# A change to a kernel

A Trainium2 kernel in raw Bass. Each change is traced through the code before it is run; then its result is given, and at the end why.

## The inputs

From the reference program:

~~~python
D_MODEL = 1024
BATCH = 1
SEQ = 256
DEPTH = 2
CHUNK = 64
D_MIX = D_MODEL
GM_WIDTH = D_MIX // 2
GM_HEADS = 8
GM_HEAD_DIM = GM_WIDTH // GM_HEADS
GM_BLOCK = 128
SB_WIDTH = D_MIX - GM_WIDTH
SB_HEADS = 8
SB_HEAD_DIM = SB_WIDTH // SB_HEADS
SB_BLOCK = 128
IN_COLS = 2 * GM_WIDTH + 3 * SB_WIDTH
PEER_HEADS = 8
PEER_QUERY_DIM = 256
PEER_HALF = PEER_QUERY_DIM // 2
N_KEYS = 128
N_EXPERTS = N_KEYS * N_KEYS
PEER_TOPK = 16
PEER_BLOCK = 128
ADA_SCALE = 0.5
EPS = 1e-6
N_EVEN = (DEPTH + 1) // 2
N_ODD = DEPTH // 2
D_FF = 2816
FFN_RES = 0.5
NORM_EPS = 1e-6
POOL_WINDOWS = (2, 4, 8, 16)
N_POOL_GROUPS = 4
POOL_WIDTH = D_MODEL // 2
POOL_GROUP = POOL_WIDTH // N_POOL_GROUPS
CONV_WIDTH = D_MODEL // 2
CONV_KERNEL = 31
AB_IN = POOL_WIDTH + 2 * CONV_WIDTH
AB_OUT = POOL_WIDTH + CONV_WIDTH
N_HEADS = 16
HEAD_DIM = 64
ATTN_WIDTH = N_HEADS * HEAD_DIM
N_IDX_HEADS = 8
IDX_DIM = 64
TOPK_MAX = 256
Q_BLOCK = 128
C_IN = sum(C_SPLITS)
REL_BUCKETS = 32
REL_MAX_DIST = 128
def setup_inputs(seed=0):
    out = dict(first_inputs(seed))
    for name, value in second_inputs(seed + 1).items():
        if name != "x":
            out[name + "_2"] = value
    for name, value in third_inputs(seed + 2).items():
        if name != "x":
            out[name + "_3"] = value
    return out
def setup_inputs(seed=0):
    import zlib
    import numpy as np
    out = dict(_drawn_inputs(seed))
    spreads = {}
    factors = {'d_skip_3': 2.758}
    for name, (base, spread) in spreads.items():
        noise = np.random.default_rng([zlib.crc32(name.encode()), seed]).standard_normal(out[name].shape)
        drawn = base * np.exp(spread * noise) if base else spread * noise
        out[name] = __import__('jax').numpy.asarray(drawn.astype(out[name].dtype))
    for name, factor in factors.items():
        out[name] = (out[name] * factor).astype(out[name].dtype)
    return out
~~~

## The kernel

This version passes the check below. Parts that the changes do not touch are left out, as marked.

~~~python
from collections import namedtuple
from contextlib import ExitStack, contextmanager
import math
import numpy as np
import concourse.bass as bass
from concourse import mybir
ALU = mybir.AluOpType
ACT = mybir.ActivationFunctionType
AX = mybir.AxisListType
F32 = mybir.dt.float32
F32R = mybir.dt.float32r
I32 = mybir.dt.int32
# ... lines 13 to 19 left out
RING = 6
# ... lines 21 to 24 left out
FF_STEPS = DFF // FF_COLS
# ... lines 26 to 49 left out
def shape_constants():
    i = np.arange(P)
    eye = np.eye(P)
    before = i[:, None] < i[None, :]
    upto = i[:, None] <= i[None, :]
    strict3 = np.concatenate([before, np.ones((P, P)), before], 1)
    count = np.minimum(np.arange(SEQ)[None] + 1, np.array([2, 4, 8, 16])[:, None])
# ... lines 57 to 64 left out
    parts = {
# ... lines 66 to 76 left out
        "invcount": np.tile((1.0 / count[:, :16]).reshape(1, -1), (P, 1)),
# ... lines 78 to 93 left out
class Program:
# ... lines 95 to 102 left out
    def place(self):
# ... lines 104 to 107 left out
        self.ring = self.sb("ring", [P, RING, SLOT])
# ... lines 109 to 115 left out
        self.after = table("after")
# ... lines 117 to 137 left out
        self.banks = [[nc.alloc_semaphore(f"stage{b}_{i}") for i in range(24)] for b in range(2)]
        self.w_landed = [nc.alloc_semaphore(f"w_landed{i}") for i in range(RING)]
        self.w_used = nc.alloc_semaphore("w_used")
        self.side_landed = [nc.alloc_semaphore(f"ada_landed{i}") for i in range(SIDE_RING)]
        self.side_used = nc.alloc_semaphore("ada_used")
        self.u_landed = [nc.alloc_semaphore(f"u_landed{i}") for i in range(URING)]
        self.v_landed = [nc.alloc_semaphore(f"v_landed{i}") for i in range(VRING)]
        self.u_used = nc.alloc_semaphore("u_used")
        self.v_used = nc.alloc_semaphore("v_used")
    def col(self, name, j=0):
        for g, rows in enumerate(PARAM_GROUPS):
            at = 0
            for n, count in rows:
                if n == name:
                    return self.prm[:, g, at + j:at + count]
                at += count
        raise KeyError(name)
    def plan(self):
# ... lines 156 to 208 left out
        self.landed_at, total = [], [0] * RING
        for n, chunk in enumerate(self.chunks):
            total[n % RING] += 16 * (len(chunk[1]) if chunk[0] == "lin" else 1)
            self.landed_at.append(total[n % RING])
        self.issued = self.taken = 0
    def load_weights(self, sp, name, side=None, hold=None, ahead=RING):
        end = self.chunk_end.get(name, self.taken)
        last = min(len(self.chunks), end + ahead)
        side_last = min(self.side_end, self.side_taken + side + SIDE_RING) if side is not None else self.side_issued
        side_first, first = self.side_issued, self.issued
        for n in range(first, last):
            due = side_last if name == "ahead" else side_first + -(-(side_last - side_first) * 3 * (n - first + 1) // (2 * (last - first)))
# ... lines 221 to 223 left out
            if n >= RING:
                sp.wait_ge(self.w_used, n - RING + 1)
            slot = self.ring[:, n % RING, :]
            kind, what = self.chunks[n]
            if kind == "lin":
                for at, w, width, src in what:
                    dst = slot[:, 0:4 * width].rearrange("p (k n) -> p k n", k=4)[:, :, at:at + w]
                    sp.dma_start(dst, src).then_inc(self.w_landed[n % RING], 16)
            else:
                dst = slot.rearrange("p (k n) -> p k n", k=2)
                sp.dma_start(dst, what).then_inc(self.w_landed[n % RING], 16)
        self.load_side(sp, side_last)
        self.issued = max(first, last)
# ... lines 237 to 249 left out
    def sum_side(self, ve, count):
        for n in range(self.side_taken, self.side_taken + count):
# ... lines 252 to 260 left out
        self.side_taken += count
# ... lines 262 to 271 left out
    def place_side(self, ctx, count):
        self.side_ring = self.sb("ada_ring", [P, SIDE_RING, SIDE_COLS], ctx=ctx)
        self.side_acc = self.sb("ada_sums", [P, 6, D], ctx=ctx)
        self.side_end += count
    def take(self, pe):
        n = self.taken
        self.taken += 1
        pe.wait_ge(self.w_landed[n % RING], self.landed_at[n])
        return self.ring[:, n % RING, :]
    @contextmanager
    def stage(self, names, weights=None, side=None, hold=None):
# ... lines 283 to 285 left out
        self.base = self.taken
        names = names.split()
        assert len(names) <= len(mine)
        with nc.Block(no_gpsimd_drain=True) as block:
# ... lines 290 to 292 left out
            if weights or side is not None:
                @block.sync
                def _(sp):
                    self.load_weights(sp, weights, side, hold, 2 if hold else RING)
            yield block, namedtuple("StageSemaphores", names)(*mine[:len(names)])
    def norm_vector(self, ve, S, scale, shift, between=None):
# ... lines 299 to 302 left out
        nc.vector.drain().then_inc(S.n_ms, 1)
        if between:
            between()
        ve.wait_ge(S.n_rstd, 1)
# ... lines 307 to 309 left out
        self.evacuate_tiles(ve, nc.vector, S, 1, scale, shift)
    def norm_gpsimd(self, pool, S):
        pool.wait_ge(S.n_ms, 1)
        self.nc.gpsimd.tensor_tensor(self.rstd[:], self.ms[:], self.neghalf[:, 0:NB], ALU.pow).then_inc(S.n_rstd, 1)
    def keep_clock(self, bank, count):
        for _ in range(count):
            self.nc.tensor.matmul(self.PS[:, bank, 0:P], self.ones, self.ident, start=True, stop=True, skip_group_check=True)
    def norm_tensor(self, pe, S, src=None, lead=17, pause=4):
        nc = self.nc
        self.keep_clock(2, lead)
        for b in range(NB):
            pe.wait_ge(S.n_xn, b + 1)
            for g in range(2):
# ... lines 323 to 326 left out
                ins.then_inc(S.n_tr, 1)
        self.keep_clock(2, pause)
    def evacuate_tiles(self, eng, ops, S, odd, scale, shift, first=None):
        for b in range(NB):
            for g in (odd,):
                eng.wait_ge(S.n_tr, 2 * b + g + 1)
                for j in range(4):
# ... lines 334 to 337 left out
                    if odd:
                        if shift is None:
                            ins = ops.tensor_scalar(out, src, scale[:, k:k + 1], None, ALU.mult)
                        else:
                            ins = ops.tensor_scalar(out, src, scale[:, k:k + 1], bias, ALU.mult, ALU.add)
                    elif shift is None:
                        ins = ops.activation(out, src, ACT.Copy, scale=scale[:, k:k + 1])
                    else:
                        ins = ops.activation(out, src, ACT.Identity, bias=bias, scale=scale[:, k:k + 1])
                ins.then_inc(first if first is not None and b == 0 else S.n_hT, 1)
    def norm_scalar(self, act, S, scale, shift):
        self.evacuate_tiles(act, self.nc.scalar, S, 0, scale, shift)
    N_HT = 4
    def project(self, pe, S, jobs, actT, kts, first=0):
# ... lines 352 to 376 left out
    def split_chunks(self, last):
        return [n for n in range(self.base, last) if n - self.base not in self.plain]
    def halves_made(self, n):
        return len(self.split_chunks(n)) - self.ahead + 1
    def weights_hi(self, act, S, first, last):
        for n in range(self.base + first, self.base + last):
            i = n % self.half_slots
            act.wait_ge(self.w_landed[n % RING], self.landed_at[n])
# ... lines 385 to 387 left out
            self.nc.scalar.copy(self.w_hi_ring[:, i, :], self.ring[:, n % RING, :]).then_inc(S.w_hi, 1)
    def weights_lo(self, ve, S, first, last):
        for n in range(self.base + first, self.base + last):
            i = n % self.half_slots
            ve.wait_ge(S.w_hi, self.halves_made(n))
            self.nc.vector.tensor_tensor(self.w_lo_ring[:, i, :], self.ring[:, n % RING, :], self.w_hi_ring[:, i, :],
                                         ALU.subtract).then_inc(S.w_lo, 1)
# ... lines 395 to 400 left out
    def tokens_lo(self, ve, S, hh):
        ve.drain()
        for g in range(2):
            ve.wait_ge(S.h_hi, g + 1)
            self.nc.vector.tensor_tensor(hh[:, 4 * g:4 * g + 4, 1, :], self.hT[:, 4 * g:4 * g + 4, :], hh[:, 4 * g:4 * g + 4, 0, :],
                                         ALU.subtract).then_inc(S.h_lo, 1)
    def project_halves(self, pe, S, jobs, tok_hi, tok_lo, kts, first=0, ready=None):
        nc = self.nc
        for j, kind in enumerate(jobs, first):
# ... lines 410 to 412 left out
            for g in range(kts // 4):
                n = self.taken
                self.taken += 1
                if n >= self.base + self.ahead:
# ... lines 417 to 419 left out
                w_hi, w_lo = [ring[:, n % self.half_slots, :].rearrange("p (k n) -> p k n", k=4)
                              for ring in (self.w_hi_ring, self.w_lo_ring)]
                for kk in range(4):
                    k = 4 * g + kk
                    st, sp = k == 0, k == kts - 1
                    if kind == "T":
                        for b in range(NB):
                            out, tok = self.PS[:, pair + b, :], slice(b * P, (b + 1) * P)
                            nc.tensor.matmul(out, tok_hi[:, k, tok], w_hi[:, kk, :], start=st, stop=False, skip_group_check=True)
                            nc.tensor.matmul(out, tok_hi[:, k, tok], w_lo[:, kk, :], start=False, stop=False, skip_group_check=True)
                            ins = nc.tensor.matmul(out, tok_lo[:, k, tok], w_hi[:, kk, :], start=False, stop=sp, skip_group_check=True)
                    else:
                        for t in range(4):
                            out, col = self.PS[:, pair + t // 2, (t % 2) * SEQ:(t % 2 + 1) * SEQ], slice(t * P, (t + 1) * P)
                            nc.tensor.matmul(out, w_hi[:, kk, col], tok_hi[:, k, :], start=(st and t % 2 == 0), stop=False, skip_group_check=True)
                            nc.tensor.matmul(out, w_hi[:, kk, col], tok_lo[:, k, :], start=False, stop=False, skip_group_check=True)
                            ins = nc.tensor.matmul(out, w_lo[:, kk, col], tok_hi[:, k, :], start=False, stop=sp, skip_group_check=True)
                ins.then_inc(self.w_used, 1)
    def leave(self, eng, j, per=2):
        eng.wait_ge(self.w_used, self.base + (j + 1) * per)
    def bank(self, j, e):
        return self.PS[:, 2 * (j % 2) + e, :]
    def freed(self, S, j):
        return (S.p_free0, S.p_free1)[j % 2]
    def load_constants(self):
        nc, a = self.nc, self.a
        with ExitStack() as ctx, self.stage("rows turned turned_out") as (block, S):
            rows = self.sb("param_rows", [P, len(PARAM_GROUPS), P], ctx=ctx)
            loads = nc.alloc_semaphore("const_landed")
            dmas = [(self.cst[:], a["shape_consts"])] + [
                (self.X[:], a["x"][0].rearrange("(b p) d -> p b d", p=P))]
            for g, group in enumerate(PARAM_GROUPS):
                at = 0
                for name, count in group:
                    src = a[name]
                    flat = src.rearrange(" ".join("abc"[:len(src.shape)]) + " -> (" + " ".join("abc"[:len(src.shape)]) + ")")
                    dmas.append((rows[at:at + count, g, :], flat.rearrange("(r p) -> r p", p=P)))
                    at += count
            @block.sync
            def _(sp):
                sp.wait_ge(loads, 16 * len(dmas))
                self.load_side(sp, SIDE_RING)
            @block.vector
            def _(ve):
                nc.vector.memset(rows[:], 0.0).then_inc(S.rows, 1)
                ve.wait_ge(S.turned, 1)
                for g in range(len(PARAM_GROUPS)):
                    ins = nc.vector.tensor_copy(self.prm[:, g, :], self.PS[:, g, 0:P])
                ins.then_inc(S.turned_out, 1)
            @block.scalar
            def _(act):
                act.wait_ge(S.rows, 1)
                for dst, src in dmas:
                    act.dma_start(dst, src).then_inc(loads, 16)
                act.wait_ge(loads, 16 * len(dmas))
            @block.tensor
            def _(pe):
                pe.wait_ge(loads, 16 * len(dmas))
                for g in range(len(PARAM_GROUPS)):
                    ins = nc.tensor.transpose(self.PS[:, g, 0:P], rows[:, g, :], self.ident)
                ins.then_inc(S.turned, 1)
    def ada_start(self):
        nc = self.nc
        group = KT * SIDE_GROUP
        with self.stage("silu summed columns", "ahead", side=group) as (block, S):
            @block.scalar
            def _(act):
                nc.scalar.activation(self.cact[:], self.col("c"), ACT.Silu).then_inc(S.silu, 1)
                act.wait_ge(S.columns, 1)
                nc.scalar.copy(self.first_mod[:], self.PS[:, 0, 0:2 * KT])
            @block.vector
            def _(ve):
                ve.wait_ge(S.silu, 1)
                self.sum_side(ve, group)
                nc.vector.drain().then_inc(S.summed, 1)
            @block.tensor
            def _(pe):
                pe.wait_ge(S.summed, 1)
                self.sum_columns(self.PS[:, 0, 0:KT], 0)
                self.sum_columns(self.PS[:, 0, KT:2 * KT], 1).then_inc(S.columns, 1)
                self.keep_clock(1, 14)
# ... lines 501 to 507 stand in the diff
            hidT_lo = self.sb("hiddenT_lo", [P, 2, SEQ], F32R, ctx=ctx)
            hT_hi = self.sb("hT_hi", [P, KT, SEQ], F32R, ctx=ctx)
            hT_lo = self.sb("hT_lo", [P, KT, SEQ], F32R, ctx=ctx)
# ... lines 511 to 516 stand in the diff
            base = self.taken
            last = 3 * FF_STEPS - 1
            def landed(c, i):
                per = self.landed_at[base + c + 3 * WINDOWS] - self.landed_at[base + c] if i is not None else 0
                return self.landed_at[base + c] if i is None else i * per + self.landed_at[base + c]
            def count(n, i, per):
                return n if i is None else i * per + n
            def product(out, left, right, start, stop):
                for a_, b_ in ((0, 0), (0, 1), (1, 0)):
                    ins = nc.tensor.matmul(out, left[a_], right[b_], start=start and a_ + b_ == 0, stop=stop and a_ == 1,
                                           skip_group_check=True)
                return ins
            def ups(c):
                return c if c < 2 else 2 + (c - 2) // 3 * 2 + (c - 2) % 3
            def halves(c):
                return ring_hi[:, c % SPLIT, :], ring_lo[:, c % SPLIT, :]
            def up(pe, c, i, parity, half, head=False):
                pe.wait_ge(S.up_lo, count(ups(c) + 1, i, 2 * WINDOWS))
                parts = [x.rearrange("p (k n) -> p k n", k=4) for x in halves(c)]
                order = [(kk, b) for b in range(NB) for kk in range(4)] if head else [(kk, b) for kk in range(4) for b in range(NB)]
                for kk, b in order:
                    k, tok = 4 * half + kk, slice(b * P, (b + 1) * P)
                    if head and kk == 0:
                        pe.wait_ge(S.hT_split, 2 * half + b + 1)
                    ins = product(self.PS[:, 2 * parity + b, :], [hT_hi[:, k, tok], hT_lo[:, k, tok]],
                                  [x[:, kk, :] for x in parts], k == 0, k == KT - 1)
                ins.then_inc(self.w_used, 1)
            def turn(pe, s, i, parity):
                pe.wait_ge(S.hid_ready, count(s + 1, i, WINDOWS))
                for t in range(2):
                    for b in range(NB):
                        ins = nc.tensor.transpose(self.PS[:, 2 * parity, t * SEQ + b * P:t * SEQ + (b + 1) * P],
# ... lines 549 to 555 stand in the diff
                for t, b in order:
                    tok = slice(b * P, (b + 1) * P)
                    for h in range(2):
                        ins = product(self.PS[:, 4 + 2 * b + h, :], [hidT_hi[:, t, tok], hidT_lo[:, t, tok]],
                                      [x[:, t, h * BANK:(h + 1) * BANK] for x in parts],
                                      first and t == 0, c == last and t == 1)
                    if c == last and b == 0 and t == 1:
                        ins.then_inc(S.first_out, 1)
                ins.then_inc(self.w_used, 1)
            @block.tensor
            def _(pe):
                def window(s, i):
                    p = (s + 1) % 2
                    up(pe, 3 * s + 2, i, p, 0)
                    turn(pe, s, i, 1 - p)
                    up(pe, 3 * s + 3, i, p, 1)
                    down(pe, s, 3 * s + 4, i, first=(s == 0 and i is None))
                for g in range(2):
                    for b in range(NB):
                        for j in range(4):
                            k = 4 * g + j
                            ins = nc.tensor.transpose(self.PS[:, 4 + 2 * b + g, j * P:(j + 1) * P],
                                                      self.X[:, b, k * P:(k + 1) * P], self.ident)
                        ins.then_inc(S.n_tr, 1)
                self.keep_clock(3, 7 if layer_norm else 14)
                up(pe, 0, None, 0, 0, head=True)
                up(pe, 1, None, 0, 1, head=True)
                window(0, None)
                with pe.Fori(0, (FF_STEPS - 3) // WINDOWS) as i:
                    for u in range(WINDOWS):
                        window(1 + u, i)
                window(FF_STEPS - 2, None)
                s = FF_STEPS - 1
                turn(pe, s, None, s % 2)
                self.keep_clock(3 - 2 * (s % 2), 5)
                down(pe, s, last, None)
                self.keep_clock(0, after)
                self.taken += 3 * FF_STEPS
            @block.scalar
            def _(act):
                def hi(c, i=None):
                    act.wait_ge(self.w_landed[(base + c) % RING], landed(c, i))
# ... lines 598 to 603 stand in the diff
                    if layer_norm:
                        nc.scalar.activation(silu[:], self.PS[:, p:p + 2, 0:FF_COLS], ACT.Silu).then_inc(S.silu_done, 1)
                    else:
                        if s == 0:
                            act.wait_ge(S.n_rstd, 1)
                        for b in range(NB):
                            ins = nc.scalar.activation(silu[:, b, :], self.PS[:, p + b, 0:FF_COLS], ACT.Silu, scale=self.rstd[:, b:b + 1])
                        ins.then_inc(S.silu_done, 1)
                def hid_hi(s, i):
                    act.wait_ge(S.hid_turned, count(s + 1, i, WINDOWS))
                    nc.scalar.copy(hidT_hi[:].rearrange("p t n -> p (t n)"), self.PS[:, 2 * (s % 2), :]).then_inc(S.hid_hi, 1)
                def window(s, i):
                    silu_step(s, i, 2 if s == 0 else 3 * s + 1)
                    for c in (3 * s + 4, 3 * s + 5):
                        if c <= last:
                            hi(c, i)
                    hid_hi(s, i)
                    if 3 * s + 6 <= last:
                        hi(3 * s + 6, i)
                if layer_norm:
                    for i, v in enumerate(layer_norm):
                        act.dma_start(lnp[:, i, :], v.partition_broadcast(P)).then_inc(ln_landed, 16)
                hi(0)
                for g in range(2):
                    for b in range(NB):
                        act.wait_ge(S.n_tr, 2 * g + b + 1)
                        if layer_norm:
                            ins = nc.scalar.copy(hT_hi[:, 4 * g:4 * g + 4, b * P:(b + 1) * P],
                                                 self.PS[:, 4 + 2 * b + g, :].rearrange("p (k n) -> p k n", k=4))
                        else:
                            for j in range(4):
                                k = 4 * g + j
                                ins = nc.scalar.activation(hT_hi[:, k, b * P:(b + 1) * P], self.PS[:, 4 + 2 * b + g, j * P:(j + 1) * P],
                                                           ACT.Copy, scale=gain[:, k:k + 1])
                        ins.then_inc(S.hT_hi, 1)
                    if g == 0:
                        hi(1)
                hi(2)
                hi(3)
                window(0, None)
                with act.Fori(0, (FF_STEPS - 3) // WINDOWS) as i:
                    for u in range(WINDOWS):
                        window(1 + u, i)
                window(FF_STEPS - 2, None)
                window(FF_STEPS - 1, None)
                if layer_norm:
                    self.layer_norm_scalar(act, S)
            @block.vector
            def _(ve):
                def lo(c, i=None):
                    ve.wait_ge(S.w_hi, count(c + 1, i, 3 * WINDOWS))
                    slot = self.ring[:, (base + c) % RING, :]
                    nc.vector.tensor_tensor(halves(c)[1], slot, halves(c)[0], ALU.subtract).then_inc(S.up_lo, 1)
                def window(s, i):
                    ve.wait_ge(S.silu_done, count(s + 1, i, WINDOWS))
                    p = 2 * (s % 2)
                    if layer_norm:
                        ins = nc.vector.tensor_tensor(hid[:], silu[:], self.PS[:, p:p + 2, FF_COLS:2 * FF_COLS], ALU.mult)
                    else:
                        for b in range(NB):
                            ins = nc.vector.scalar_tensor_tensor(hid[:, b, :], self.PS[:, p + b, FF_COLS:2 * FF_COLS], self.rstd[:, b:b + 1],
                                                                 silu[:, b, :], ALU.mult, ALU.mult)
                    ins.then_inc(S.hid_ready, 1)
                    if 3 * s + 5 < last:
                        lo(3 * s + 5, i)
                    ve.wait_ge(S.hid_hi, count(s + 1, i, WINDOWS))
                    flat = "p t n -> p (t n)"
                    nc.vector.tensor_tensor(hidT_lo[:].rearrange(flat), self.PS[:, p, :], hidT_hi[:].rearrange(flat),
                                            ALU.subtract).then_inc(S.hid_lo, 1)
                    if 3 * s + 6 <= last:
                        lo(3 * s + 6, i)
                def squares(b):
                    nc.vector.tensor_tensor_reduce(self.xn[:, b, :], self.X[:, b, :], self.X[:, b, :], 1.0 / D, EPS,
                                                   ALU.mult, ALU.add, self.ms[:, b:b + 1])
                if not layer_norm:
                    squares(0)
                lo(0)
                for g in range(2):
                    for b in range(NB):
                        ve.wait_ge(S.hT_hi, 2 * g + b + 1)
                        if layer_norm:
                            tiles = slice(4 * g, 4 * g + 4), slice(b * P, (b + 1) * P)
                            ins = nc.vector.tensor_tensor(hT_lo[:, tiles[0], tiles[1]],
                                                          self.PS[:, 4 + 2 * b + g, :].rearrange("p (k n) -> p k n", k=4),
                                                          hT_hi[:, tiles[0], tiles[1]], ALU.subtract)
                        else:
                            for j in range(4):
                                k, tok = 4 * g + j, slice(b * P, (b + 1) * P)
                                ins = nc.vector.scalar_tensor_tensor(hT_lo[:, k, tok], self.PS[:, 4 + 2 * b + g, j * P:(j + 1) * P],
                                                                     gain[:, k:k + 1], hT_hi[:, k, tok], ALU.mult, ALU.subtract)
                        ins.then_inc(S.hT_split, 1)
                    if g == 0:
                        lo(1)
                if not layer_norm:
                    squares(1)
                    nc.vector.drain().then_inc(S.n_ms, 1)
                for c in range(2, 4):
                    lo(c)
                if not layer_norm:
                    ve.wait_ge(S.n_rstd, 1)
                else:
                    ve.wait_ge(S.n_tr, 4)
                    for b in range(NB):
                        nc.vector.tensor_scalar(self.X[:, b, :], self.X[:, b, :], ALPHA, None, ALU.mult)
                    nc.vector.drain()
                window(0, None)
                with ve.Fori(0, (FF_STEPS - 3) // WINDOWS) as i:
                    for u in range(WINDOWS):
                        window(1 + u, i)
                window(FF_STEPS - 2, None)
                window(FF_STEPS - 1, None)
                out = self.PS[:, 4:8, :].rearrange("p (b h) n -> p b (h n)", b=NB)
                for b in range(NB):
                    if b == 0:
                        ve.wait_ge(S.first_out, 1)
                    else:
                        ve.wait_ge(self.w_used, base + 3 * FF_STEPS)
                    nc.vector.scalar_tensor_tensor(self.X[:, b, :], out[:, b, :], 0.5, self.X[:, b, :], ALU.mult, ALU.add)
                    if layer_norm:
                        nc.vector.drain()
                        self.layer_norm_mean(ve, S, b)
                if layer_norm:
                    ve.wait_ge(ln_landed, 32)
                    for b in range(NB):
                        self.layer_norm_scale(ve, S, lnp, b)
            @block.gpsimd
            def _(pool):
                if not layer_norm:
# ... lines 732 to 740 stand in the diff
        for b in range(NB):
            eng.wait_ge(S.n_tr, 2 * b + odd + 1)
            copy(self.hT[:, 4 * odd:4 * odd + 4, b * P:(b + 1) * P],
                 self.PS[:, 4 + 2 * b + odd, :].rearrange("p (k n) -> p k n", k=4)).then_inc(S.n_hT, 1)
    def layer_norm_mean(self, ve, S, b):
        nc = self.nc
        nc.vector.reduce_sum(self.mu[:, b:b + 1], self.X[:, b, :], AX.X)
        nc.vector.drain()
        nc.vector.tensor_scalar(self.negmu[:, b:b + 1], self.mu[:, b:b + 1], -1.0 / D, None, ALU.mult)
        nc.vector.drain().then_inc(S.l_mu, 1)
    def layer_norm_scalar(self, act, S):
        for b in range(NB):
            act.wait_ge(S.l_mu, b + 1)
            self.nc.scalar.activation(self.hT[:, 4 * b:4 * b + 4, :].rearrange("p k n -> p (k n)"), self.X[:, b, :], ACT.Square,
                                      bias=self.negmu[:, b:b + 1], accum_out=self.ms[:, b:b + 1])
            self.nc.scalar.drain().then_inc(S.l_ms, 1)
    def layer_norm_gpsimd(self, pool, S):
        nc = self.nc
        for b in range(NB):
            pool.wait_ge(S.l_ms, b + 1)
            nc.gpsimd.tensor_scalar(self.mu[:, b:b + 1], self.ms[:, b:b + 1], 1.0 / D, LN_EPS, ALU.mult, ALU.add)
            nc.gpsimd.drain()
            nc.gpsimd.tensor_tensor(self.rstd[:, b:b + 1], self.mu[:, b:b + 1], self.neghalf[:, b:b + 1], ALU.pow).then_inc(S.l_rstd, 1)
    def layer_norm_scale(self, ve, S, lnp, b):
        nc = self.nc
        nc.vector.scalar_tensor_tensor(self.xn[:, b, :], self.X[:, b, :], self.negmu[:, b:b + 1], lnp[:, 0, :], ALU.add, ALU.mult)
        nc.vector.drain()
        ve.wait_ge(S.l_rstd, b + 1)
        nc.vector.scalar_tensor_tensor(self.X[:, b, :], self.xn[:, b, :], self.rstd[:, b:b + 1], lnp[:, 1, :], ALU.mult, ALU.add)
    def final_norm(self, gain, lead):
        nc = self.nc
        with ExitStack() as ctx, self.stage("ms rstd done") as (block, S):
            g = self.sb("final_gain", [P, D], ctx=ctx)
            landed = nc.alloc_semaphore("gain_landed_" + str(self.n_stage))
            @block.tensor
            def _(pe):
                self.keep_clock(0, lead)
            @block.scalar
            def _(act):
                act.dma_start(g[:], gain.partition_broadcast(P)).then_inc(landed, 16)
            @block.vector
            def _(ve):
                for b in range(NB):
                    nc.vector.tensor_tensor_reduce(self.xn[:, b, :], self.X[:, b, :], self.X[:, b, :], 1.0 / D, EPS,
                                                   ALU.mult, ALU.add, self.ms[:, b:b + 1])
                nc.vector.drain().then_inc(S.ms, 1)
                ve.wait_ge(S.rstd, 1)
                ve.wait_ge(landed, 16)
                for b in range(NB):
                    nc.vector.scalar_tensor_tensor(self.X[:, b, :], self.X[:, b, :], self.rstd[:, b:b + 1], g[:],
                                                   ALU.mult, ALU.mult)
            @block.gpsimd
            def _(pool):
                pool.wait_ge(S.ms, 1)
                nc.gpsimd.tensor_tensor(self.rstd[:], self.ms[:], self.neghalf[:, 0:NB], ALU.pow).then_inc(S.rstd, 1)
    def store(self, out):
        nc = self.nc
        stored = nc.alloc_semaphore("stored")
        with self.stage("") as (block, S):
            @block.scalar
            def _(act):
                act.dma_start(out[0].rearrange("(b p) d -> p b d", p=P), self.X[:]).then_inc(stored, 16)
                act.wait_ge(stored, 16)
    def mixer(self, l):
        nc, a = self.nc, self.a
        with ExitStack() as ctx:
            U = self.sb("gelu_u", [P, NB, HALF], ctx=ctx)
            V = self.sb("gelu_v", [P, NB, HALF], ctx=ctx)
            QT = self.sb("stick_qT", [P, 4, SEQ], ctx=ctx)
            KT_ = self.sb("stick_kT", [P, 4, SEQ], ctx=ctx)
            SV = self.sb("stick_v", [P, NB, HALF], ctx=ctx)
            Y = self.sb("mixed", [P, NB, D], ctx=ctx)
            vgain = self.sb("v_gain", [P, HALF], ctx=ctx)
            ws = self.sb("gm_w", [P, HEADS, P], ctx=ctx)
            side = nc.alloc_semaphore(f"mixer_side{l}")
            group = KT * SIDE_GROUP
            bias = self.col("ada_b")[:, 6 * KT * l:]
            with self.stage("n_ms n_rstd n_xn n_tr n_hT p_free0 p_free1", f"mix_in{l}", side=2 * group) as (block, S):
# ... lines 819 to 840 left out
                def _(ve):
# ... lines 842 to 847 left out
                    for j, dst, scale in ((2, QT, 0.125), (3, KT_, 1.0)):
                        count = left * 5 // 8 if j == 2 else left // 2
                        self.sum_side(ve, count)
                        left -= count
                        self.leave(ve, j)
                        for e in range(2):
                            nc.vector.tensor_scalar(dst[:, 2 * e:2 * e + 2, :].rearrange("p t n -> p (t n)"),
                                                    self.bank(j, e), scale, None, ALU.mult).then_inc(self.freed(S, j), 1)
# ... lines 856 to 859 left out
            with ExitStack() as inner, self.stage("scores sp keep summed expo att pv wT wT_out v_ms v_rstd v_hat gated gated_out gate_sum ada_sum",
# ... lines 861 to 931 left out
                def _(act):
                    def log_keep(h):
# ... lines 934 to 937 left out
                        nc.scalar.activation(sp[:, i, :], ab[:, i, :], ACT.Exp, scale=-1.0)
# ... lines 939 to 1021 left out
            with self.stage("n_ms n_rstd n_xn n_tr n_hT p_free0 p_free1 summed columns", f"mix_out{l}",
# ... lines 1023 to 1025 left out
                halves = Y[:].rearrange("p b (g n) -> p (b g) n", g=2)
# ... lines 1027 to 1045 left out
                def _(ve):
                    for i, name in enumerate(("out_norm_a", "out_norm_b")):
                        nc.vector.tensor_copy(gains[:, 4 * i:4 * i + 4], self.col(name)[:, 4 * l:4 * l + 4])
                    for i in range(4):
                        nc.vector.tensor_tensor_reduce(self.xn[:, i // 2, (i % 2) * HALF:(i % 2 + 1) * HALF], halves[:, i, :], halves[:, i, :], 1.0 / HALF, EPS,
                                                       ALU.mult, ALU.add, ms4[:, i:i + 1])
                    nc.vector.drain().then_inc(S.n_ms, 1)
                    ve.wait_ge(S.n_rstd, 1)
                    for i in range(4):
                        ins = nc.vector.tensor_scalar(halves[:, i, :], halves[:, i, :], rs4[:, i:i + 1], None, ALU.mult)
# ... lines 1056 to 1063 left out
                def _(pool):
                    pool.wait_ge(S.n_ms, 1)
                    nc.gpsimd.tensor_tensor(rs4[:], ms4[:], self.neghalf[:, 0:4], ALU.pow).then_inc(S.n_rstd, 1)
# ... lines 1067 to 1083 left out
    def peer(self, l):
        nc, a = self.nc, self.a
        with ExitStack() as ctx:
# ... lines 1087 to 1092 left out
            side = nc.alloc_semaphore(f"peer_side{l}")
# ... lines 1094 to 1121 left out
            def slot_landed(sem, ring, m):
                return sem[m % ring], 16 * (m // ring + 1)
# ... lines 1124 to 1152 left out
            def pairs(ve, S, p):
# ... lines 1154 to 1159 left out
                nc.vector.tensor_tensor(shifted[:, r], ts[:, r], ts[:, r, 0:1].to_broadcast([P, heads, TOPK]),
                                        ALU.subtract).then_inc(S.shifted, 1)
# ... lines 1162 to 1200 left out
            with self.stage(
                    "n_ms n_rstd n_xn n_tr n_hT0 n_hT p_free0 p_free1 back keysT keysT_out half scores score_out "
# ... lines 1203 to 1219 left out
                def _(pe):
                    def scores(j, first, last, blocks=range(NB)):
                        for b in blocks:
                            for i in range(first, last):
# ... lines 1224 to 1282 left out
                def _(act):
# ... lines 1284 to 1289 left out
                    def collect(j, first, last, count, blocks=range(NB)):
                        for i, b in enumerate(blocks):
                            act.wait_ge(S.scores, count + i + 1)
                            nc.scalar.copy(SC[:, b, LISTS * j + first:LISTS * j + last].rearrange("p i n -> p (i n)"),
                                           self.PS[:, 4 + b, first * P:last * P]).then_inc(S.score_out, 1)
# ... lines 1295 to 1318 left out
                    for p, (b, h, heads) in enumerate(work):
# ... lines 1320 to 1325 left out
                        for n in range(start[p], start[p] + TOPK * heads):
                            if n not in tail:
# ... lines 1328 to 1330 left out
                                ins = nc.scalar.activation(diag[:, r % NDIAG, :], self.ident, ACT.Copy,
                                                           scale=wts[:, column(n):column(n) + 1])
# ... lines 1333 to 1335 left out
                def _(ve):
# ... lines 1337 to 1379 left out
                    for b in range(NB):
                        nc.vector.tensor_tensor_reduce(self.xn[:, b, :], self.X[:, b, :], self.X[:, b, :], 1.0 / D, EPS,
                                                       ALU.mult, ALU.add, self.ms[:, b:b + 1])
                        nc.vector.drain().then_inc(S.n_ms, 1)
                    for b in range(NB):
                        ve.wait_ge(S.n_rstd, b + 1)
# ... lines 1386 to 1412 left out
                def _(pool):
                    def gather(n, table, rows, ring, landed):
                        m = l * slots + n
                        pool.indirect_dma_start(rows[:, m % ring, :], None, a[table].rearrange("l n d -> (l n) d"),
                                                bass.IndirectOffsetOnAxis(ap=E[:, work[item_of[n]][0], column(n):column(n) + 1], axis=0)
                                                ).then_inc(landed[m % ring], 16)
# ... lines 1419 to 1434 left out
                    for b in range(NB):
                        pool.wait_ge(S.n_ms, b + 1)
                        nc.gpsimd.tensor_tensor(self.rstd[:, b:b + 1], self.ms[:, b:b + 1], self.neghalf[:, b:b + 1], ALU.pow).then_inc(S.n_rstd, 1)
# ... lines 1438 to 1445 left out
    def pool_conv(self):
        nc, a = self.nc, self.a
        PAD = KERN - 1
        with ExitStack() as ctx:
# ... lines 1450 to 1457 left out
            side = nc.alloc_semaphore("pool_w_landed")
            gain = self.col("mix_norm_2")[:, 0:KT]
            self.place_halves(ctx, 2)
            with ExitStack() as inner, self.stage(
                    "n_ms n_rstd n_xn n_tr n_hT p_free0 p_free1 w_hi w_lo h_hi h_lo sig", "ab_in") as (block, S):
# ... lines 1463 to 1498 left out
            with self.stage("diag conv_pe pool_in pool_mm pool_out mean_mm centred var_mm c_var c_rstd c_diag c_spread zn conv_out sq w_hi w_lo y_pool y_hi y_conv") as (block, S):
# ... lines 1500 to 1511 left out
                def _(act):
                    n = 0
                    for c in (2, 3):
                        for j in range(KERN):
                            if n >= NDIAG:
                                act.wait_ge(S.conv_pe, n - NDIAG + 1)
                            nc.scalar.activation(diag[:, n % NDIAG, :], self.ident, ACT.Copy, scale=taps[:, j, c:c + 1]).then_inc(S.diag, 1)
# ... lines 1519 to 1526 left out
                    for c in range(4):
                        nc.scalar.activation(YT[:, 4 + c, :], conv[:, c, :], ACT.Silu, bias=b[:, c:c + 1], scale=g[:, c:c + 1])
# ... lines 1529 to 1567 left out
                def _(ve):
# ... lines 1569 to 1581 left out
                    for g, s in enumerate((s2, s4, s2, s4)):
                        ins = nc.vector.tensor_tensor(diff[:, g, :], s[:, g, 16:W], u[:, g, 16:W], ALU.subtract)
# ... lines 1584 to 1594 left out
                    scale = self.col("pool_scale_2")
                    for g in range(4):
                        nc.vector.tensor_scalar(YT[:, g, :], self.PS[:, 2 + g // 2, (g % 2) * SEQ:(g % 2 + 1) * SEQ],
                                                scale[:, g:g + 1], None, ALU.mult)
# ... lines 1599 to 1602 left out
                    nc.vector.tensor_tensor(conv[:], conv[:], row[:].unsqueeze(1).to_broadcast([P, 4, SEQ]), ALU.subtract)
# ... lines 1604 to 1614 left out
                    for i, c in enumerate((slice(0, 4), slice(4, 6), slice(6, 8))):
                        ve.wait_ge(S.y_hi, i + 1)
                        nc.vector.tensor_tensor(YT_lo[:, c, :], YT[:, c, :], YT_hi[:, c, :], ALU.subtract)
# ... lines 1618 to 1624 left out
    def output_projection(self, name, YT_hi, YT_lo, ahead):
        self.ahead = ahead
        with self.stage("p_free0 p_free1 w_hi w_lo", name) as (block, S):
# ... lines 1628 to 1637 left out
    def attention(self, block, S, ctx, heads, dh, QT, KT_, V, mask, bias, YT_hi, YT_lo):
# ... lines 1639 to 1691 left out
        def _(ve):
# ... lines 1693 to 1710 left out
            def out_lo(h):
                ve.wait_ge(S.a_hi, h + 1)
                nc.vector.tensor_tensor(YT_lo[rows(h), h // per, :], self.PS[rows(h), 4 + h % 2, 0:SEQ], YT_hi[rows(h), h // per, :],
                                        ALU.subtract).then_inc(S.a_out, 1)
# ... lines 1715 to 1750 left out
    def sparse_attention(self):
# ... lines 1752 to 1754 left out
        with ExitStack() as ctx:
# ... lines 1756 to 1766 left out
            side = nc.alloc_semaphore("dsa_side")
# ... lines 1768 to 1770 left out
            with ExitStack() as inner, self.stage(
                    "n_ms n_rstd n_xn n_tr n_hT p_free0 p_free1 w_hi w_lo h_hi h_lo rb rb_out index relu used", "c_in") as (block, S):
# ... lines 1773 to 1776 left out
                halves = hh[:, :, 0, :], hh[:, :, 1, :], KT
                @block.tensor
                def _(pe):
# ... lines 1780 to 1783 left out
                    self.project_halves(pe, S, ["F"], *halves, ready=S.h_lo)
# ... lines 1785 to 1795 left out
                    self.project_halves(pe, S, ["F"], *halves, first=2)
# ... lines 1797 to 1804 left out
                    self.project_halves(pe, S, ["F"] * 3 + ["T"] * 2, *halves, first=3)
# ... lines 1806 to 1838 left out
                def _(ve):
# ... lines 1840 to 1896 left out
                    nc.vector.tensor_scalar(mask[:], mask[:], 1.0, -NEG, ALU.subtract, ALU.mult)
# ... lines 1898 to 1914 left out
    def turn_plain(self, pe, S, src):
        for b in range(NB):
            for g in range(2):
# ... lines 1918 to 1921 left out
                ins.then_inc(S.n_tr, 1)
# ... lines 1923 to 1932 left out
    def mamba(self, ctx, YS, QT, hh):
        nc, a = self.nc, self.a
        XS = self.sb("ssm_x", [P, NB, SSM_D], ctx=ctx)
        with ExitStack() as scan:
# ... lines 1937 to 1940 left out
            side = nc.alloc_semaphore("ssm_rows_landed")
# ... lines 1942 to 1945 left out
            with ExitStack() as inner, self.stage(
                    "n_tr n_hT p_free0 p_free1 raw conv silu dt1 dt2 aexp turned turned_out h_hi", "ssm_in") as (block, S):
# ... lines 1948 to 1972 left out
                def _(act):
# ... lines 1974 to 1982 left out
                    nc.scalar.activation(dta[:], dta[:], ACT.Exp, scale=-1.0)
# ... lines 1984 to 2015 left out
                def _(ve):
# ... lines 2017 to 2040 left out
                    for i in range(8):
# ... lines 2042 to 2054 left out
                        if i == 2:
                            ve.wait_ge(S.h_hi, 1)
                            nc.vector.tensor_tensor(hh[:, :, 1, :], self.hT[:], hh[:, :, 0, :], ALU.subtract)
            with ExitStack() as inner, self.stage(
# ... lines 2059 to 2122 left out
                def _(act):
                    def operands(n):
# ... lines 2125 to 2127 left out
                        for r in range(SSM_R // 2, SSM_R):
                            h = SSM_R * g + r
                            ins = nc.scalar.activation(lhs[:, n % 2, r, :], self.after, ACT.Copy, scale=DA[:, c, h:h + 1])
# ... lines 2131 to 2180 left out
        with ExitStack() as inner, self.stage("p_free0 p_free1 w_hi w_lo z z_used g_ms g_rstd g_y turned scaled out_hi out_lo", "ssm_z") as (block, S):
# ... lines 2182 to 2230 left out
            def _(ve):
# ... lines 2232 to 2257 left out
                for i in range(8):
# ... lines 2259 to 2262 left out
                    nc.vector.tensor_tensor(YT_lo[:, k, tok], yw[:, i % 2, :].rearrange("p (k n) -> p k n", k=4), YT_hi[:, k, tok],
                                            ALU.subtract).then_inc(S.out_lo, 1)
# ... lines 2265 to 2270 left out
        with self.stage("p_free0 p_free1 w_hi w_lo", "ssm_out") as (block, S):
# ... lines 2272 to 2286 left out
    def moba(self, ctx, YS, QT, hh):
# ... lines 2288 to 2293 left out
        side = nc.alloc_semaphore("moba_side")
        self.place_halves(ctx, 2)
        with ExitStack() as inner:
            KT_ = self.sb("moba_kT", [P, KT, SEQ], ctx=inner)
            V = self.sb("moba_v", [P, NB, D], ctx=inner)
            with self.stage("p_free0 p_free1 w_hi w_lo", "att_in") as (block, S):
# ... lines 2300 to 2325 left out
        with self.stage("p_free0 p_free1 w_hi w_lo pre sig", "att_out") as (block, S):
# ... lines 2327 to 2367 left out
        with self.stage("n_tr h_hi h_lo p_free0 p_free1 w_hi w_lo l_mu l_ms l_rstd", "mix3_out") as (block, S):
            @block.tensor
            def _(pe):
                for g in range(2):
                    for b in range(NB):
# ... lines 2373 to 2375 left out
                        ins.then_inc(S.n_tr, 1)
# ... lines 2377 to 2381 left out
            def _(act):
                for i in range(4):
                    g, b = i // 2, i % 2
                    act.wait_ge(S.n_tr, i + 1)
# ... lines 2386 to 2390 left out
            def _(ve):
                for b in range(NB):
                    nc.vector.tensor_scalar(self.X[:, b, :], self.X[:, b, :], ALPHA, None, ALU.mult)
                for i in range(4):
# ... lines 2395 to 2397 left out
                    nc.vector.tensor_tensor(hh[:, tiles[0], 1, tiles[1]], self.PS[:, 4 + 2 * b + g, :].rearrange("p (k n) -> p k n", k=4),
                                            hh[:, tiles[0], 0, tiles[1]], ALU.subtract).then_inc(S.h_lo, 1)
# ... lines 2400 to 2452 left out
~~~

## The check

Each version is built for the chip and then run in the instruction-level simulator with its race detector on. The run must end, and the outputs must be finite and agree with the reference within bounds. A version can fail by a data race, a semaphore race, a deadlock, NaN or inf, wrong values, a read of memory that it has not written, or a refusal by the build. The simulator fills memory that was never written with NaN and refuses most reads of bytes that still belong to an earlier tile. The race detector takes semaphore waits and drains, with what follows from them, as order. Queue order serves between TensorE's matmuls and transposes, except in the row-tile case below; on another engine it does not order a compute instruction's write after an earlier compute instruction's read, whatever the distance. It also counts as data races, when nothing orders them, two engines on one PSUM bank and 32-partition quadrant, reads included; two matmuls from different row tiles of one tiling mode into one bank and quadrant; and two Pool instructions in which different Q7 cores both read or both write the same 16 partitions, the cores being counted from each operand's start partition. A wait on an engine's compute instruction covers its earlier compute instructions. Most reads of SBUF or PSUM bytes last written under another tensor's name are refused, padding included.

## Change 1, to the kernel above

~~~diff
--- before.py
+++ after.py
@@ -501,7 +501,7 @@
     def ffn(self, name, gain=None, layer_norm=None, after=4):
         nc = self.nc
         with ExitStack() as ctx, self.stage(
-                "n_ms n_rstd n_tr hT_hi hT_split w_hi up_lo down_lo silu_done hid_ready hid_turned hid_hi hid_lo first_out l_mu l_ms l_rstd", name) as (block, S):
+                "n_ms n_rstd n_tr hT_hi hT_split w_hi up_lo down_neg silu_done hid_ready hid_turned hid_hi hid_lo first_out l_mu l_ms l_rstd", name) as (block, S):
             silu = self.sb("silu_gate", [P, NB, FF_COLS], ctx=ctx)
             hid = self.sb("hidden", [P, NB, FF_COLS], ctx=ctx)
             hidT_hi = self.sb("hiddenT_hi", [P, 2, SEQ], F32R, ctx=ctx)
@@ -511,6 +511,7 @@
             ring_hi = self.sb("ring_hi", [P, SPLIT, SLOT], F32R, ctx=ctx)
             ring_lo = self.sb("ring_lo", [P, SPLIT, SLOT], F32R, ctx=ctx)
             WINDOWS = 4
+            down_even, down_odd = (nc.alloc_semaphore(f"down_lo_{parity}_{name}") for parity in ("even", "odd"))
             if layer_norm:
                 lnp = self.sb("ln_params", [P, 2, D], ctx=ctx)
                 ln_landed = nc.alloc_semaphore("ln_landed_" + name)
@@ -549,7 +550,7 @@
                                                   hid[:, b, t * P:(t + 1) * P], self.ident)
                 ins.then_inc(S.hid_turned, 1)
             def down(pe, s, c, i, first=False):
-                pe.wait_ge(S.down_lo, count(s + 1, i, WINDOWS))
+                pe.wait_ge(down_odd if s % 2 else down_even, count(16 * (s // 2 + 1), i, 8 * WINDOWS))
                 pe.wait_ge(S.hid_lo, count(s + 1, i, WINDOWS))
                 parts = [x.rearrange("p (t n) -> p t n", t=2) for x in halves(c)]
                 order = [(t, b) for b in range(NB) for t in range(2)] if c == last else [(t, b) for t in range(2) for b in range(NB)]
@@ -598,6 +599,8 @@
                     if c >= SPLIT:
                         act.wait_ge(self.w_used, count(base + c - SPLIT + 1, i, 3 * WINDOWS))
                     nc.scalar.copy(halves(c)[0], self.ring[:, (base + c) % RING, :]).then_inc(S.w_hi, 1)
+                    if c == last or c > 2 and c % 3 == 1:
+                        nc.scalar.activation(halves(c)[1], self.ring[:, (base + c) % RING, :], ACT.Copy, scale=-1.0).then_inc(S.down_neg, 1)
                 def silu_step(s, i, used):
                     act.wait_ge(self.w_used, count(base + used, i, 3 * WINDOWS))
                     p = 2 * (s % 2)
@@ -732,9 +735,9 @@
                     self.norm_gpsimd(pool, S)
                 for s in range(FF_STEPS):
                     c = min(3 * s + 4, last)
-                    pool.wait_ge(S.w_hi, c + 1)
-                    nc.gpsimd.tensor_tensor(halves(c)[1], self.ring[:, (base + c) % RING, :], halves(c)[0],
-                                            ALU.subtract).then_inc(S.down_lo, 1)
+                    pool.wait_ge(S.down_neg, s + 1)
+                    nc.gpsimd.dma_start(halves(c)[1], self.ring[:, (base + c) % RING, :], accum_op=ALU.add).then_inc(
+                        down_odd if s % 2 else down_even, 16)
                 if layer_norm:
                     self.layer_norm_gpsimd(pool, S)
     def copy_tiles(self, eng, copy, S, odd):
~~~

### Trace

1. Hunks in order.
- Stage names: `down_lo` becomes `down_neg`. The list still has 17 names, against 24 semaphores in a bank.
- Two fresh semaphores per call, `down_even` and `down_odd`.
- `down(pe, ...)` waits on one of them, in units of 16.
- Act's `hi(c)` gains a second activation for down chunks, writing `halves(c)[1]`, a slot of `ring_lo`.
- Pool: the subtract becomes an accumulating DMA from `self.ring` into `halves(c)[1]`, +16 on the semaphore of its parity. Its wait moves from `w_hi` to `down_neg`.

2. Arithmetic. Before: lo = ring - hi, written as F32R. Now Act writes `ACT.Copy, scale=-1.0` of the ring, and the DMA adds the ring. `hi` is the same copy without the sign, into the same F32R type; rounding that is symmetric in sign gives -hi. The sum is then ring - hi, written to an F32R tensor. The value stands.

3. Is the DMA legal? The source appears to be F32 (the default of `self.sb`), and the destination is F32R. The Trainium skill's DMA page ties accumulate and cast during a DMA to SWDGE, that is to GpSimd, and says that a float32r destination casts. `nc.gpsimd.dma_start(... accum_op=ALU.add)` is on that queue. The skill names no ban on combining the two, which leaves some doubt. Size: the down chunk is `slot.rearrange("p (k n) -> p k n", k=2)` with n up to D = 1024, so SLOT is 2048 elements, exactly the 2048 elements that page gives as the CCE maximum. Both sides are SBUF with 128 partitions in dim 0, and each element is named once.

4. Which chunks get a negated half? DFF is 2816 and the step is 256 columns (hid is transposed as two 128 tiles), so FF_STEPS = 11 and last = 32. Pool takes `min(3 * s + 4, last)`: 4, 7, ..., 31, then 32. Act's test is `c == last or c > 2 and c % 3 == 1`: 4, 7, ..., 31 and 32; chunk 1 is excluded by c > 2. In the loop, windows s = 1..4 have the Python values c = 7..18, whose remainders hold on the second trip because a trip is 12 chunks. Two trips cover s = 1..8. Window 9 issues `hi(31)` and `hi(32)`; window 10 issues none. Increments: 1 + 8 + 2 = 11, meeting `pool.wait_ge(S.down_neg, s + 1)` up to 11. Vector's `if 3 * s + 5 < last` skips 32, so it does not overwrite that half.

5. PE thresholds: `count(16 * (s // 2 + 1), i, 8 * WINDOWS)`. s = 0: even 16. Trip 0: s = 1 odd 16, s = 2 even 32, s = 3 odd 32, s = 4 even 48. Trip 1 adds 32: s = 5 odd 48, s = 6 even 64, s = 7 odd 64, s = 8 even 80. Then s = 9 odd 80, s = 10 even 96. Pool's cumulative totals are the same: six even DMAs reach 96, five odd ones 80. Two windows of each parity per trip make 32, so the stride is right.

6. Act's new write against earlier users of that slot. The slot was last read by the matmuls of chunk c - SPLIT. In `hi`, `act.wait_ge(self.w_used, count(base + c - SPLIT + 1, ...))` precedes both writes, and the matmul's `ins.then_inc(self.w_used, 1)` fires on completion. Vector's earlier `lo`, or the earlier DMA, into the slot was waited for by PE before those matmuls. Ordered by that line.

7. Act's write against the DMA's read and write of the same bytes: the increment sits on the new activation, and Pool waits for it before issuing. DMA against PE: the full 16 are awaited. Does PE still know that hi is finished? `down` waits for the DMA, Pool waited for `down_neg`, and a wait on Act's instruction covers the earlier copy. So the removed `w_hi` wait on Pool leaves nothing open.

8. DMA against later writers. Reloading ring slot n % 6 needs `sp.wait_ge(self.w_used, n - RING + 1)`, which PE gives only after the DMA wait; that covers Act's second ring read too. The next writer of the lo slot is Act or Vector at c + SPLIT: Act waits for `w_used` c + 1, and Vector waits for that chunk's `w_hi`, which Act raises afterwards. Both follow PE's use.

9. Can two DMAs share a semaphore in flight? The Trainium skill's DMA page warns that a later DMA's early increments can then fill an earlier wait. Take s and s + 2. Down s is the (3s + 5)th use. Window s + 2 of Act opens with `silu_step(s, i, ... 3 * s + 1)`, which for s + 2 is 3s + 7, past it. So the negated half for s + 2 does not exist until DMA s has been consumed.

10. The tail breaks that pattern: the half for s = 10 (chunk 32) is made in window 9, where `silu_step` waits only for 28 uses, while down 8 is use 29. What remains is `hi(32)`'s wait for 33 - SPLIT uses. With SPLIT at most 4 it is 29 or more, which closes it; with 6, DMA 10 could post on `down_even` while PE still waits there for 80. SPLIT's line is left out. The slot index is static in a loop of 12 chunks per trip, so SPLIT divides 12. Act prepares exactly chunks 0 to 3 before window 0, which fits 4. The page shows no more.

11. Deadlock? Act's added instruction has no wait of its own. Pool's loop follows the chunks in Act's order. DMA s needs only `hi(3s + 4)`, made before `hid_hi(s)`; for SPLIT of 3 or 4 the `w_used` counts wanted (`hi(3s + 5)`: 3s + 6 - SPLIT) are below the 3s + 4 uses PE reaches before down s. At s = 10, `hi(32)` wants at most 30, and PE has 31 before down 9. No cycle appears.

12. Remaining places. `no_gpsimd_drain=True` skips a Pool drain at the end, but PE awaited all 11 DMAs. `layer_norm_gpsimd` uses none of their bytes. The new semaphores carry `name`, as do chunk ends, and start unused; two more per call fit as far as the printed allocations show. No buffer grows. A DVE two-port operation can delay descriptor writing, which costs time only.

13. Weighing. No certain fault was met. The riskiest new access is the accumulating DMA into `halves(c)[1]`, closed by `pool.wait_ge(S.down_neg, s + 1)` before it and by PE's parity wait after it. Left open are the tail on `down_even` if SPLIT exceeds 4, which would be a semaphore race, and a possible refusal of accumulate into F32R. The forecast is a pass.

Verdict before the run: it passes the check (chance of passing: 73 in 100).

### Result

The version passed the check. It also gave the right result on a Trainium2 chip.

## Why change 1 passed

A near version failed with a semaphore race:

~~~text
SemaphoreRace: Pool (I-12833) increments semaphore 132:stage1_8 from 16 to 32 and is not ordered after PE (I-11998)'s wait for it >= 16, which can be met by Pool (I-12831) (incremented it to 16) and also by this update: on hardware the wait may pass after either.
~~~

From that version to this one:

~~~diff
--- before.py
+++ after.py
@@ -502,5 +502,5 @@
         nc = self.nc
         with ExitStack() as ctx, self.stage(
-                "n_ms n_rstd n_tr hT_hi hT_split w_hi up_lo down_neg down_lo silu_done hid_ready hid_turned hid_hi hid_lo first_out l_mu l_ms l_rstd", name) as (block, S):
+                "n_ms n_rstd n_tr hT_hi hT_split w_hi up_lo down_neg silu_done hid_ready hid_turned hid_hi hid_lo first_out l_mu l_ms l_rstd", name) as (block, S):
             silu = self.sb("silu_gate", [P, NB, FF_COLS], ctx=ctx)
             hid = self.sb("hidden", [P, NB, FF_COLS], ctx=ctx)
@@ -512,4 +512,5 @@
             ring_lo = self.sb("ring_lo", [P, SPLIT, SLOT], F32R, ctx=ctx)
             WINDOWS = 4
+            down_even, down_odd = (nc.alloc_semaphore(f"down_lo_{parity}_{name}") for parity in ("even", "odd"))
             if layer_norm:
                 lnp = self.sb("ln_params", [P, 2, D], ctx=ctx)
@@ -550,5 +551,5 @@
                 ins.then_inc(S.hid_turned, 1)
             def down(pe, s, c, i, first=False):
-                pe.wait_ge(S.down_lo, count(16 * (s + 1), i, 16 * WINDOWS))
+                pe.wait_ge(down_odd if s % 2 else down_even, count(16 * (s // 2 + 1), i, 8 * WINDOWS))
                 pe.wait_ge(S.hid_lo, count(s + 1, i, WINDOWS))
                 parts = [x.rearrange("p (t n) -> p t n", t=2) for x in halves(c)]
@@ -736,5 +737,6 @@
                     c = min(3 * s + 4, last)
                     pool.wait_ge(S.down_neg, s + 1)
-                    nc.gpsimd.dma_start(halves(c)[1], self.ring[:, (base + c) % RING, :], accum_op=ALU.add).then_inc(S.down_lo, 16)
+                    nc.gpsimd.dma_start(halves(c)[1], self.ring[:, (base + c) % RING, :], accum_op=ALU.add).then_inc(
+                        down_odd if s % 2 else down_even, 16)
                 if layer_norm:
                     self.layer_norm_gpsimd(pool, S)
~~~

The easiest place to break is the completion count of the accumulating DMA. The rule comes from the message and the DMA page alike: a wait must not be reachable by an increment that it does not count, unless that increment is ordered after the wait or after the increments that it counts.

In the near version every step adds 16 to `S.down_lo`, the ninth stage name, hence `stage1_8`. PE's `>= 16` is down 0's wait. Step 1's DMA needs only `down_neg` 2, made at `hi(7)`; window 1 of Act opens after 4 uses, and `hi(7)` itself waits for 8 - SPLIT, which is 4 where SPLIT is 4, while down 0 is use 5. So the increment from 16 to 32 is not ordered after that wait; the message says this of Pool I-12833 and PE I-11998. Nor is it ordered after the increment to 16, since Pool does not wait for step 0's DMA before it issues step 1's.

Here `down_odd if s % 2 else down_even` puts neighbouring steps on different semaphores. The next DMA of one parity is s + 2. Its half is made after `silu_step` waits for `3 * s + 1`, which is 3s + 7 counted from s, and down s is use 3s + 5. At the tail, chunk 32 is made a window early, after a wait for only 28; `hi(32)`'s own wait for `c - SPLIT + 1` must then cover use 29, which needs SPLIT of at most 4. SPLIT's line is not printed. The near version's race needs at least 4, since with 3 `hi(7)` would wait for use 5, and the clean run needs at most 4.

The trace in hindsight. The forecast was right, and for the right cause. Step 9 decided it: two DMAs on one semaphore, closed by 3s + 7 against 3s + 5. That is also the near version's fault one step apart, 4 uses against use 5. Step 10 found the one exception, chunk 32.

Recounted: 11 increments of `down_neg`, even total 96, odd total 80, 32 per trip of each parity, 29 uses at down 8.

Step 10 rested on the left-out SPLIT and inferred 4; the clean run settles that the tail is ordered. The run also settles step 3's doubt, accumulation into F32R on the Pool queue, on the simulator and on the chip. The second fault named as possible, a race at the tail, is absent from the passing version.

To carry over. When a compute instruction becomes a DMA in a pipelined loop, check for each wait whether the next DMA on the same semaphore can be issued both before that wait has passed and before the DMAs that it counts have completed. Recount the last steps separately where an operand is prepared a window early.
